# Thinning of loop-entry semaphore waits across the Activation, Vector and Pool streams of the two-layer trunk kernel

A Trainium2 kernel in raw Bass, reviewed for correctness before it was run.

## The reference

~~~python
import math
import jax, jax.numpy as jnp
from jax import lax
import numpy as np
D_MODEL = 1024
BATCH = 1
SEQ = 1024
DEPTH = 2
DEC_BATCH = 1
DEC_SEQ = 64
PAST_LEN = 512
CHUNK = 64
WIDTH_A = 512
WIDTH_B = 512
MIX_WIDTH = WIDTH_A + WIDTH_B
SSM_GROUP_CH = 16
SSM_GROUPS = WIDTH_A // SSM_GROUP_CH
SSM_STATE = 64
POOL_WINDOWS = (2, 4, 8, 16)
POOL_GROUPS = len(POOL_WINDOWS)
POOL_GROUP_CH = WIDTH_B // POOL_GROUPS
POOL_HIST = max(POOL_WINDOWS) - 1
D_FF = 4 * D_MODEL
RMS_EPS = 1e-5
DT_MIN = 1e-3
DT_MAX = 1e-1
kernel_name = "s5_pool_hybrid_stream_step"
def rmsnorm(x, g):
    xf = x.astype(jnp.float32)
    y = xf * lax.rsqrt(jnp.mean(xf * xf, axis=-1, keepdims=True) + RMS_EPS)
    return (y * g.astype(jnp.float32)).astype(x.dtype)
def _scan_op(e1, e2):
    a1, b1 = e1
    a2, b2 = e2
    return a1 * a2, a2 * b1 + b2
def s5_mixer(u, h0, lam_re, lam_im, log_dt, b_re, b_im, c_re, c_im, d, w_glu):
    bsz, L, _ = u.shape
    f32 = jnp.float32
    lam = lax.complex(lam_re.astype(f32), lam_im.astype(f32))
    dt = jnp.exp(log_dt.astype(f32))[:, None]
    lam_dt = lam * dt
    lam_bar = jnp.exp(lam_dt)
    b = lax.complex(b_re.astype(f32), b_im.astype(f32))
    b_bar = ((lam_bar - 1.0) / lam)[..., None] * b
    c = lax.complex(c_re.astype(f32), c_im.astype(f32))
    blk = min(L, CHUNK)
    nblk = L // blk
    ug = u.astype(f32).reshape(bsz, nblk, blk, SSM_GROUPS, SSM_GROUP_CH).transpose(1, 0, 2, 3, 4)
    lam_pow = jnp.exp(lam_dt[None] * jnp.arange(1, blk + 1, dtype=f32)[:, None, None])
    a_elems = jnp.broadcast_to(lam_bar, (bsz, blk, SSM_GROUPS, SSM_STATE))
    def step(h, u_blk):
        bu = jnp.einsum('btgc,gpc->btgp', u_blk.astype(jnp.complex64), b_bar)
        _, hs = lax.associative_scan(_scan_op, (a_elems, bu), axis=1)
        hs = hs + lam_pow[None] * h[:, None]
        y = jnp.einsum('gcp,btgp->btgc', c, hs).real
        return hs[:, -1], y
    h_last, ys = lax.scan(step, h0, ug)
    y = ys.transpose(1, 0, 2, 3, 4).reshape(bsz, L, WIDTH_A)
    y = y + d.astype(f32) * u.astype(f32)
    z = jax.nn.gelu(y)
    out = z * jax.nn.sigmoid(z @ w_glu.astype(f32))
    return out.astype(u.dtype), h_last
def pool_mixer(u, hist, start_pos, w_pool, scale):
    bsz, L, _ = u.shape
    full = jnp.concatenate([hist.astype(u.dtype), u], axis=1)
    ff = full.astype(jnp.float32)
    cs0 = jnp.concatenate([jnp.zeros((bsz, 1, WIDTH_B), jnp.float32), lax.cumsum(ff, axis=1)], axis=1)
    pos = jnp.arange(L) + start_pos
    groups = []
    for k, w in enumerate(POOL_WINDOWS):
        sl = slice(k * POOL_GROUP_CH, (k + 1) * POOL_GROUP_CH)
        wsum = cs0[:, POOL_HIST + 1:POOL_HIST + 1 + L, sl] - cs0[:, POOL_HIST + 1 - w:POOL_HIST + 1 - w + L, sl]
        cnt = jnp.minimum(pos + 1, w).astype(jnp.float32)[None, :, None]
        groups.append(wsum / cnt)
    pooled = jnp.stack(groups, axis=2)
    diff = pooled - u.astype(jnp.float32).reshape(bsz, L, POOL_GROUPS, POOL_GROUP_CH)
    y = jnp.einsum('blkc,kcd->blkd', diff, w_pool.astype(jnp.float32)).reshape(bsz, L, WIDTH_B)
    y = y * scale.astype(jnp.float32)
    new_hist = full[:, -POOL_HIST:]
    return y.astype(u.dtype), new_hist
def trunk_layer(x, h0, pool_hist, start_pos, g_mix, g_ffn, w_in, lam_re, lam_im, log_dt,
                b_re, b_im, c_re, c_im, d, w_glu, w_pool, pool_scale, w_out, w_ff1, w_ff2):
    hn = rmsnorm(x, g_mix)
    proj = hn @ w_in
    u_a = proj[..., :WIDTH_A]
    u_b = proj[..., WIDTH_A:]
    y_a, h_last = s5_mixer(u_a, h0, lam_re, lam_im, log_dt, b_re, b_im, c_re, c_im, d, w_glu)
    y_b, new_hist = pool_mixer(u_b, pool_hist, start_pos, w_pool, pool_scale)
    x = x + jnp.concatenate([y_a, y_b], axis=-1) @ w_out
    hf = rmsnorm(x, g_ffn)
    x = x + jnp.square(jax.nn.relu(hf @ w_ff1)) @ w_ff2
    return x, h_last, new_hist
def setup_inputs(seed: int = 0) -> dict:
    key = jax.random.key(seed)
    ks = jax.random.split(key, 24)
    f32 = jnp.float32
    nrm = lambda k, s, sc: jax.random.normal(k, s, f32) * sc
    n_idx = jnp.arange(SSM_STATE, dtype=f32)
    lam_re = -0.5 + 0.01 * jax.random.normal(ks[5], (DEPTH, SSM_GROUPS, SSM_STATE), f32)
    lam_im = math.pi * n_idx[None, None, :] + 0.01 * jax.random.normal(ks[6], (DEPTH, SSM_GROUPS, SSM_STATE), f32)
    log_dt = jax.random.uniform(ks[7], (DEPTH, SSM_GROUPS), f32, math.log(DT_MIN), math.log(DT_MAX))
    return {
        "x_prompt": nrm(ks[0], (BATCH, SEQ, D_MODEL), 1.0),
        "x_sample": nrm(ks[1], (DEC_BATCH, DEC_SEQ, D_MODEL), 1.0),
        "state_ssm_re": nrm(ks[2], (DEPTH, DEC_BATCH, SSM_GROUPS, SSM_STATE), 0.1),
        "state_ssm_im": nrm(ks[3], (DEPTH, DEC_BATCH, SSM_GROUPS, SSM_STATE), 0.1),
        "state_pool": nrm(ks[4], (DEPTH, DEC_BATCH, POOL_HIST, WIDTH_B), 1.0),
        "g_mix": 1.0 + nrm(ks[8], (DEPTH, D_MODEL), 0.02),
        "g_ffn": 1.0 + nrm(ks[9], (DEPTH, D_MODEL), 0.02),
        "w_in": nrm(ks[10], (DEPTH, D_MODEL, MIX_WIDTH), D_MODEL ** -0.5),
        "ssm_lambda_re": lam_re,
        "ssm_lambda_im": lam_im,
        "ssm_log_dt": log_dt,
        "ssm_b_re": nrm(ks[11], (DEPTH, SSM_GROUPS, SSM_STATE, SSM_GROUP_CH), (2 * SSM_GROUP_CH) ** -0.5),
        "ssm_b_im": nrm(ks[12], (DEPTH, SSM_GROUPS, SSM_STATE, SSM_GROUP_CH), (2 * SSM_GROUP_CH) ** -0.5),
        "ssm_c_re": nrm(ks[13], (DEPTH, SSM_GROUPS, SSM_GROUP_CH, SSM_STATE), (2 * SSM_STATE) ** -0.5),
        "ssm_c_im": nrm(ks[14], (DEPTH, SSM_GROUPS, SSM_GROUP_CH, SSM_STATE), (2 * SSM_STATE) ** -0.5),
        "ssm_d": nrm(ks[15], (DEPTH, WIDTH_A), 1.0),
        "w_glu": nrm(ks[16], (DEPTH, WIDTH_A, WIDTH_A), WIDTH_A ** -0.5),
        "w_pool": nrm(ks[17], (DEPTH, POOL_GROUPS, POOL_GROUP_CH, POOL_GROUP_CH), POOL_GROUP_CH ** -0.5),
        "pool_scale": 1.0 + nrm(ks[18], (DEPTH, WIDTH_B), 0.05),
        "w_out": nrm(ks[19], (DEPTH, MIX_WIDTH, D_MODEL), MIX_WIDTH ** -0.5),
        "w_ff1": nrm(ks[20], (DEPTH, D_MODEL, D_FF), D_MODEL ** -0.5),
        "w_ff2": nrm(ks[21], (DEPTH, D_FF, D_MODEL), D_FF ** -0.5),
        "g_final": 1.0 + nrm(ks[22], (D_MODEL,), 0.02),
    }
def reference(x_prompt, x_sample, state_ssm_re, state_ssm_im, state_pool, g_mix, g_ffn, w_in,
              ssm_lambda_re, ssm_lambda_im, ssm_log_dt, ssm_b_re, ssm_b_im, ssm_c_re, ssm_c_im,
              ssm_d, w_glu, w_pool, pool_scale, w_out, w_ff1, w_ff2, g_final):
    f32 = jnp.float32
    xp = x_prompt
    xs = x_sample
    p_re, p_im, p_pool, s_re, s_im, s_pool = [], [], [], [], [], []
    for l in range(DEPTH):
        lw = (g_mix[l], g_ffn[l], w_in[l], ssm_lambda_re[l], ssm_lambda_im[l], ssm_log_dt[l],
              ssm_b_re[l], ssm_b_im[l], ssm_c_re[l], ssm_c_im[l], ssm_d[l], w_glu[l], w_pool[l],
              pool_scale[l], w_out[l], w_ff1[l], w_ff2[l])
        h0_p = jnp.zeros((xp.shape[0], SSM_GROUPS, SSM_STATE), jnp.complex64)
        hist_p = jnp.zeros((xp.shape[0], POOL_HIST, WIDTH_B), xp.dtype)
        xp, hp_last, hist_p_new = trunk_layer(xp, h0_p, hist_p, 0, *lw)
        p_re.append(hp_last.real)
        p_im.append(hp_last.imag)
        p_pool.append(hist_p_new)
        h0_s = lax.complex(state_ssm_re[l].astype(f32), state_ssm_im[l].astype(f32))
        xs, hs_last, hist_s_new = trunk_layer(xs, h0_s, state_pool[l], PAST_LEN, *lw)
        s_re.append(hs_last.real)
        s_im.append(hs_last.imag)
        s_pool.append(hist_s_new)
    y_prompt = rmsnorm(xp, g_final)
    y_sample = rmsnorm(xs, g_final)
    new_p_ssm_re = jnp.stack(p_re, axis=0)
    new_p_ssm_im = jnp.stack(p_im, axis=0)
    new_p_pool = jnp.stack(p_pool, axis=0)
    new_s_ssm_re = jnp.stack(s_re, axis=0)
    new_s_ssm_im = jnp.stack(s_im, axis=0)
    new_s_pool = jnp.stack(s_pool, axis=0)
    return (y_prompt, y_sample, new_p_ssm_re, new_p_ssm_im, new_p_pool, new_s_ssm_re, new_s_ssm_im, new_s_pool)
_drawn_inputs = setup_inputs
def setup_inputs(seed=0):
    import zlib
    import numpy as np
    out = dict(_drawn_inputs(seed))
    spreads = {}
    factors = {'ssm_lambda_re': 3.14, 'ssm_c_re': 3.127, 'ssm_c_im': 3.169, 'g_final': 2.815}
    for name, (base, spread) in spreads.items():
        noise = np.random.default_rng([zlib.crc32(name.encode()), seed]).standard_normal(out[name].shape)
        drawn = base * np.exp(spread * noise) if base else spread * noise
        out[name] = __import__('jax').numpy.asarray(drawn.astype(out[name].dtype))
    for name, factor in factors.items():
        out[name] = (out[name] * factor).astype(out[name].dtype)
    return out
~~~

## The kernel before

This version passed the check below.

Parts that the change does not touch are left out, as marked.

~~~python
from contextlib import ExitStack
import numpy as np
import concourse.bass as bass
from concourse import mybir
F32 = mybir.dt.float32
F32R = mybir.dt.float32r
ALU = mybir.AluOpType
ACT = mybir.ActivationFunctionType
P = 128
DM = 1024
LAYERS = 2
SEQ, DSEQ = 1024, 64
BLK = 8
JP, JS = SEQ // BLK, DSEQ // BLK
J = JP + JS
T = BLK * J
KD = DM // P
KA = 4
DFF = 4 * DM
GROUPS, CH, ST = 32, 16, 64
GP = GROUPS // 2
EPS = 1e-5
CHUNKS = ((0, 3), (3, 6), (6, 8))
WIDE = 3 * J
B_WIN, B_WOB, B_GLU, B_WOA, B_FF = 0, 8, 12, 14, 18
FFC = DFF // P // KD
NB = B_FF + 2 * KD * FFC
T_WIN, T_POOL, T_WOB, T_GLU, T_WOA, T_FF = 0, 8, 12, 20, 24, 32
NT = T_FF + 2 * KD * FFC
S_SUM1, S_PREP, S_DRIVE, S_SUM2 = 0, 3, 19, 35
NS = 38
NM = 17
C_LRE, C_LIM, C_LDT = 0, 16, 32
C_M = 48
C_BRE = C_M + NM * GP
C_BIM, C_CRE, C_CIM = C_BRE + 256, C_BRE + 512, C_BRE + 768
C_ID = C_BRE + 1024
C_HIST = C_ID + 128
C_RC = C_HIST + 64
NPP = C_RC + 64
L_FFN, L_NEXT, L_SCALE, NLP = 0, 8, 16, 20
D_D, D_INIT, ND = 0, 32, 64
TWO_PI = 6.283185307179586
# ... lines 44 to 46 left out
MAGIC = 12582912.0
def hybrid_trunk(nc, x_in, w_blocks, w_pool, prep_in, gain0, layer_in, dstate_in,
                 y_out, pool_out, ssm_out):
    x_hist = nc.dram_tensor("x_kept", (LAYERS + 1, KD, P, T), F32, kind="Internal").ap()
    ua_dram = nc.dram_tensor("ua_dram", (KA * P, BLK, J), F32, kind="Internal").ap()
    ya_dram = nc.dram_tensor("ya_dram", (KA * P, BLK, J), F32, kind="Internal").ap()
    bt_dram = nc.dram_tensor("bt_dram", (P, GP, 2, P), F32, kind="Internal").ap()
    cy_dram = nc.dram_tensor("cy_dram", (P, GP, 2, P), F32, kind="Internal").ap()
    k_dram = nc.dram_tensor("k_dram", (CH, GROUPS, 240), F32, kind="Internal").ap()
    with ExitStack() as ctx:
        base = ((nc.sbuf_base + 31) // 32) * 32
        words = (nc.sbuf_usable_end - base) // 4
        def at(name, offset, shape, dt=F32):
            assert offset + int(np.prod(shape[1:])) <= words, name
            return nc.alloc_sbuf_tensor_at(name, list(shape), dt, offset=base + 4 * offset)
        def sem(name):
            return ctx.enter_context(nc.semaphore(name))
# ... lines 64 to 67 left out
        H = KD * T
# ... lines 69 to 80 left out
        G = 3 * H
# ... lines 82 to 111 left out
        R = G + 2 * H
# ... lines 113 to 115 left out
        A = R + 6144
# ... lines 117 to 124 left out
        S = A + 3264
# ... lines 126 to 131 left out
        ps = [ctx.enter_context(nc.psum_tensor(f"tile{i}", [P, 3, 512], F32)) for i in range(2)]
        sm = [ctx.enter_context(nc.psum_tensor(f"small{i}", [P, 512], F32)) for i in range(2)]
        raw_landed = [sem(f"raw_landed{i}") for i in range(2)]
        whi_made = sem("whi_made")
        wlo_made = sem("wlo_made")
        tile_done = sem("tile_done")
        tile_free = sem("tile_free")
        small_done = sem("small_done")
        small_free = sem("small_free")
# ... lines 141 to 162 left out
        cy_out = sem("cy_out")
        k_out = sem("k_out")
        zero_set = sem("zero_set")
        k_zero = sem("k_zero")
        ua_out = sem("ua_out")
        ublk_in = sem("ublk_in")
        hist_made = sem("hist_made")
        hist_out_s = sem("hist_out_s")
        diff_made = sem("diff_made")
        wp_in = sem("wp_in")
# ... lines 173 to 179 left out
        pre_p = sem("pre_p")
        scan_v = sem("scan_v")
        st_v = sem("st_v")
        st_p = sem("st_p")
        fin_made = sem("fin_made")
        fin_out = sem("fin_out")
        ya_out = [sem(f"ya_out{i}") for i in range(4)]
        ya_in = [sem(f"ya_in{i}") for i in range(4)]
        gelu_made = sem("gelu_made")
        z_made = sem("z_made")
        zlo_made = sem("zlo_made")
        sig_made = sem("sig_made")
        yah_made = sem("yah_made")
        ya_made = sem("ya_made")
        sq_v = sem("sq_v")
        ghi_made = sem("ghi_made")
        hid_made = sem("hid_made")
        y_made = sem("y_made")
        y_out_s = sem("y_out_s")
        def tile_of(t, m):
            return t[:, bass.ds(m, 1), :].rearrange("p a n -> p (a n)")
        def f32(ap):
            return ap.bitcast(F32)
        def halves(tile, flat, also=()):
            yield (tile[:, 0:2, 0:WIDE], flat[:, 0:2 * WIDE].rearrange("p (c n) -> p c n", c=2),
                   *(a[:, 0:2 * WIDE].rearrange("p (c n) -> p c n", c=2) for a in also))
            yield (tile[:, 2, 0:2 * J], flat[:, 2 * WIDE:T], *(a[:, 2 * WIDE:T] for a in also))
        class Steps:
            def __init__(self, eng, semaphore):
                self.eng, self.sem, self.base, self.n = eng, semaphore, 0, 0
            def __call__(self, ins):
                ins.then_inc(self.sem, 1)
                self.n += 1
            def wait(self):
                self.eng.wait_ge(self.sem, self.base + self.n)
            def enter(self, i, per_turn):
                self.saved = (self.base, self.n)
                self.base, self.n = self.base + self.n + i * per_turn, 0
            def leave(self, turns, per_turn):
                assert self.n == per_turn, (self.n, per_turn)
                self.base, self.n = self.saved[0], self.saved[1] + turns * per_turn
        def quarter(t, q, *rest):
            return t[(slice(None), slice(4 * q, 4 * q + 4), *rest)]
        def rotate(step, tensor_tensor, tmp, q, src, dst, shift, sign, told=None):
            for a, n in ((0, JP - shift), (JP, JS - shift)):
                cos, sin = (quarter(rot[:, i], q, slice(0, n)) for i in range(2))
                re, im = (quarter(src, q, i, slice(a, a + n)) for i in range(2))
                t0, t1 = (tmp[:, i, 0:4 * n].rearrange("p (g j) -> p g j", j=n) for i in range(2))
                for ri, (u, w_, op) in enumerate(((re, im, ALU.subtract if sign > 0 else ALU.add),
                                                  (im, re, ALU.add if sign > 0 else ALU.subtract))):
                    step.wait()
                    step(tensor_tensor(t0, cos, u, ALU.mult))
                    step(tensor_tensor(t1, sin, w_, ALU.mult))
                    step.wait()
                    ins = tensor_tensor(quarter(dst, q, ri, slice(a + shift, a + shift + n)), t0, t1, op)
                    if told is not None and a and ri:
                        ins.then_inc(told, 1)
                    else:
                        step(ins)
        block = ctx.enter_context(nc.Block())
        @block.sync
        def _(sp):
            sp.dma_start(g0[:, :], gain0).then_inc(const_in, 16)
            for s in range(2):
                sp.dma_start(raw[:, s, :], w_blocks[s]).then_inc(raw_landed[s], 16)
            with sp.Fori(1, LAYERS * NB // 2 + 1) as i:
                for s in range(2):
                    b = 2 * i + s
                    sp.wait_ge(wlo_made, b - 1)
# ... lines 249 to 252 left out
        def _(pe):
            def product(tile, slot, half, n_k, xh, xl, ready=None):
                for k in range(n_k):
                    if ready:
                        ready(k)
                    for n, (wt, xt) in enumerate(((whi, xh), (whi, xl), (wlo, xh))):
                        lhs = wt[:, slot, (half * n_k + k) * P:(half * n_k + k + 1) * P]
                        for c, (a, b) in enumerate(CHUNKS):
                            last = pe.matmul(ps[tile][:, c, 0:(b - a) * J], lhs, xt[:, k, a * J:b * J],
                                             start=(k == 0 and n == 0), stop=(k == n_k - 1 and n == 2))
                last.then_inc(tile_done, 1)
            def tile_at(n):
                pe.wait_ge(tile_free, n + 1)
            def block_at(b):
                pe.wait_ge(wlo_made, b + 1)
# ... lines 268 to 276 left out
            with pe.Fori(0, LAYERS) as l:
                LB, LT, LS = l * NB, l * NT, l * NS
# ... lines 279 to 299 left out
                for t in range(KD):
                    tile_at(LT + t)
                    block_at(LB + t)
                    def ready(k):
                        if t == 0:
                            pe.wait_ge(h_made, l * 16 + k + 1)
                        if t == 1 and k == 2:
                            sum_part(S_SUM1, 2, LS, 2 * l)
                    product(t % 2, t % 2, 0, KD, hhi, hlo, ready)
# ... lines 309 to 315 left out
                for i in range(KA):
# ... lines 317 to 319 left out
                    for c, (a, b) in enumerate(CHUNKS):
                        out = ps[i % 2][:, c, 0:(b - a) * J].rearrange("p (t j) -> p t j", j=J)
                        pe.matmul(out[:, :, 0:JP], wp[:, k, :], ub[:, k, a:b, 2:2 + JP], start=True, stop=True)
                        mm = pe.matmul(out[:, :, JP:J], wp[:, k, :], ub[:, k, a:b, JP + 4:J + 4],
                                       start=True, stop=True)
                    mm.then_inc(tile_done, 1)
                def half_blocks(b0, t0, i, xh, xl, ready):
                    block_at(LB + b0 + i)
                    for h in range(2):
                        tile_at(LT + t0 + 2 * i + h)
                        product(h, i % 2, h, KA, xh, xl, ready if i == 0 and h == 0 else None)
                for i in range(4):
                    half_blocks(B_WOB, T_WOB, i, ybh, ybl,
                                lambda k: pe.wait_ge(tile_free, LT + T_POOL + KA + 2))
                    if i == 0:
                        pe.wait_ge(bt_in, 16 * (l + 1))
# ... lines 336 to 376 left out
                for m in range(KD):
                    def ready(k):
                        if m == 0:
                            pe.wait_ge(h_made, l * 16 + 8 + k + 1)
                        if m == 1 and k == 2:
                            sum_part(S_SUM2, 2, LS, 2 * l + 1)
                    ff_tile(m % 2, m, hhi, hlo, ready)
# ... lines 384 to 398 left out
        def _(act):
            act.sem_inc(small_free, 2)
            def split_hi(b, s):
                act.wait_ge(raw_landed[s], 16 * (b + 1))
                act.activation(whi[:, s, :], raw[:, s, :], ACT.Copy).then_inc(whi_made, 1)
            def finish(m, phase_no, gain, keep):
                if m > 2:
                    act.wait_ge(sq_added, 7 * phase_no + m - 2)
                dst = (tr, ts)[m % 2] if m else rms
                act.activation(dst[:, :], x[:, m, :], ACT.Square).then_inc(sq_made, 1)
                act.activation(hhi[:, m, :], x[:, m, :], ACT.Copy, scale=gain[:, m:m + 1]).then_inc(hhi_made, 1)
                if keep is not None:
                    act.dma_start(keep, x[:, m, :]).then_inc(x_kept, 16)
            def roots(s, first):
                for c, (a, b) in enumerate(CHUNKS):
                    act.wait_ge(small_done, first + s + c + 1)
                    act.activation(rms[:, a * J:b * J], sm[(s + c) % 2][:, 0:(b - a) * J], ACT.Sqrt,
                                   scale=1.0 / DM, bias=eps_col[:, :]).then_inc(small_free, 1)
            for m in range(KD):
                act.dma_start(x[:, m, :], x_in[m]).then_inc(x_in_s[m], 16)
            split_hi(0, 0)
            act.wait_ge(const_in, 16)
            for m in range(KD):
                act.wait_ge(x_in_s[m], 16)
                finish(m, 0, g0, x_hist[0, m])
            split_hi(0, 1)
            act.wait_ge(ones_set, 1)
            with act.Fori(0, LAYERS) as l:
                LB, LT, LS = l * NB, l * NT, l * NS
                def ahead(b, t):
                    act.wait_ge(tile_done, LT + t + 1)
                    split_hi(l * (NB // 2) + b // 2 + 1, b % 2)
                def prep(q):
                    s = S_PREP + 4 * q
                    for ri in range(2):
                        act.wait_ge(small_done, LS + s + ri + 1)
                        if ri == 0:
                            act.wait_ge(bt_out, 16 * (l * 4 + q))
                        act.activation(btst[:, :, ri, :], sm[(s + ri) % 2][:, :].rearrange("p (g n) -> p g n", n=P),
                                       ACT.Copy).then_inc(small_free, 1)
                    act.wait_ge(small_free, LS + s + 2 + 2)
                    act.dma_start(bt_dram[:, 4 * q:4 * q + 4, :, :], btst[:, :, :, :]).then_inc(bt_out, 16)
                    for hb in range(2):
                        act.wait_ge(small_done, LS + s + 2 + hb + 1)
                        act.wait_ge(k_out, 16 * (l * 8 + 2 * q + hb))
                        act.activation(kst[:, :, :], sm[(s + hb) % 2][0:CH, :].rearrange("p (g n) -> p g n", n=P),
                                       ACT.Copy).then_inc(small_free, 1)
                        act.wait_ge(small_free, LS + s + 2 + hb + 1 + 2)
                        act.dma_start(k_dram[:, 8 * q + hb:8 * q + 8:2, 112:240], kst[:, :, :]).then_inc(k_out, 16)
                roots(S_SUM1, LS)
                ahead(0, 0)
                act.wait_ge(pp_in, 16 * (l + 1))
                act.activation(pa_q[:, 0, :], pp[:, C_LDT:C_LDT + GP], ACT.Exp).then_inc(prep_a, 1)
                act.wait_ge(prep_v, l * 2 + 1)
                act.activation(pa_mag[:, :, :], pa_mag[:, :, :], ACT.Exp).then_inc(prep_a, 1)
                act.activation(pa_s[:, :, :], pa_r[:, :, :], ACT.Sin).then_inc(prep_a, 1)
                act.activation(pa_k[:, :, :], pa_r[:, :, :], ACT.Sin, scale=0.5).then_inc(prep_a, 1)
                for t in range(1, KD):
                    ahead(t, t)
                    q = {2: 0, 3: 1, 5: 2, 7: 3}.get(t)
                    if q is not None:
                        prep(q)
                act.wait_ge(bt_out, 64 * (l + 1))
                act.wait_ge(k_out, 128 * (l + 1))
                act.wait_ge(cy_out, 128 * (l + 1))
                act.wait_ge(diff_made, l * KA + KA)
                act.wait_ge(lp_in, 16 * (l + 1))
                for i in range(KA):
                    k = KA - 1 - i
                    act.wait_ge(tile_done, LT + T_POOL + i + 1)
                    for pt_, out in halves(ps[i % 2], ybh[:, k, :]):
                        ins = act.activation(out, pt_, ACT.Copy, scale=lp[:, L_SCALE + k:L_SCALE + k + 1])
                    ins.then_inc(ybh_made, 1)
                ahead(B_WOB, T_WOB + 1)
                act.wait_ge(ua_out, 64 * (l + 1))
                for g in range(GP):
                    n = S_DRIVE + g
                    act.wait_ge(small_done, LS + n + 1)
                    act.activation(w[:, g, :, :], sm[n % 2][:, 0:2 * J].rearrange("p (r j) -> p r j", j=J),
# ... lines 478 to 480 left out
                for q in range(4):
                    act.wait_ge(carry_free, l * GP + 4 * q + 4)
                    for tau in range(BLK):
                        act.dma_start(ya_dram[q * P:(q + 1) * P, tau, :].rearrange("(g c) j -> c g j", c=CH),
                                      ublk[CH * tau:CH * tau + CH, 8 * q:8 * q + 8, :]).then_inc(ya_out[q], 16)
                act.wait_ge(fin_made, 4 * (l + 1))
                for q in range(4):
                    act.wait_ge(ya_out[q], 16 * BLK * (l + 1))
# ... lines 489 to 496 left out
                for m in range(KA):
                    act.wait_ge(tile_done, LT + T_GLU + m + 1)
                    for pt_, out in halves(ps[m % 2], (tr, ts)[m % 2][:, :]):
                        ins = act.activation(out, pt_, ACT.Sigmoid)
                    ins.then_inc(sig_made, 1)
                    if m % 2:
                        ahead(B_GLU + m // 2, T_GLU + m)
                    act.wait_ge(tile_free, LT + T_GLU + m + 1 + 2)
                    act.activation(yah[:, m, :], ya[:, m, :], ACT.Copy).then_inc(yah_made, 1)
                for m in range(KD):
                    act.wait_ge(tile_free, LT + T_WOA + m + 1 + 2)
                    finish(m, 2 * l + 1, lp[:, L_FFN:L_FFN + KD], None)
                    if m % 2:
                        ahead(B_WOA + m // 2, T_WOA + m)
                def hidden(n, c, out):
                    act.wait_ge(tile_free, LT + T_FF + 16 * c + n + 1 + 2)
                    act.activation(out, tr[:, :], ACT.Square).then_inc(ghi_made, 1)
                def ahead_ff(c, n, m2, odd):
                    act.wait_ge(tile_done, LT + T_FF + 16 * c + n + 2 * m2 + odd + 1)
                    split_hi(l * (NB // 2) + (B_FF + n) // 2 + 8 * c + m2 + 1, odd)
                roots(S_SUM2, LS)
# ... lines 518 to 529 left out
                for m in range(KD):
                    act.wait_ge(tile_free, LT + T_FF + 16 * (FFC - 1) + 8 + m + 1 + 2)
                    finish(m, 2 * l + 2, lp[:, L_NEXT:L_NEXT + KD], x_hist[bass.ds(l + 1, 1), m].rearrange("a p n -> (a p) n"))
                    ahead_ff(FFC - 1, 8, m // 2, m % 2)
# ... lines 534 to 538 left out
            act.wait_ge(x_kept, 16 * KD * (LAYERS + 1))
            act.wait_ge(hist_out_s, 16 * LAYERS)
            act.wait_ge(fin_out, 16 * LAYERS)
        @block.vector
        def _(v):
            step = Steps(v, dve)
            v.sem_inc(tile_free, 2)
            def split_lo(b, s):
                v.wait_ge(whi_made, b + 1)
# ... lines 548 to 566 left out
            with v.Fori(0, LAYERS) as l:
                LB, LT = l * NB, l * NT
# ... lines 569 to 652 left out
                        src = dst
                    tt(src[:, :, 2:4], src[:, :, 2:4],
                       pp[:, C_RC + 16 * k:C_RC + 16 * k + 16].rearrange("p (t j) -> p t j", j=2), ALU.mult)
                    step.wait()
                    step(v.scalar_tensor_tensor(ub[:, k, :, 2:JP + 2], src[:, :, 2:JP + 2], 0.5 ** (k + 1),
                                                ub[:, k, :, 2:JP + 2], ALU.mult, ALU.subtract))
                    step.wait()
                    v.scalar_tensor_tensor(ub[:, k, :, JP + 4:J + 4], src[:, :, JP + 4:J + 4], 0.5 ** (k + 1),
                                           ub[:, k, :, JP + 4:J + 4], ALU.mult, ALU.subtract).then_inc(diff_made, 1)
                inverse(S_SUM1, l * NS, l * 6)
                for t in range(KD):
                    v.wait_ge(tile_done, LT + t + 1)
                    if t < KA:
                        for pt_, out, r in halves(ps[t % 2], ua[:, t, :], (rms[:, :],)):
                            ins = v.tensor_tensor(out, pt_, r, ALU.mult)
                        ins.then_inc(tile_free, 1)
                    else:
                        k = KD - 1 - t
                        if t == KA:
                            v.wait_ge(x_kept, 16 * KD * (l + 1))
                            step(v.memset(ub[:, :, :, 0:2], 0.0))
                            step(v.tensor_copy(ub[:, :, :, JP + 2:JP + 4].rearrange("p k t j -> p (k t) j"),
                                               pp[:, C_HIST:C_HIST + 64].rearrange("p (a j) -> p a j", j=2)))
                            step(v.memset(s0[:, :, 0:1], 0.0))
                            step(v.memset(s1[:, :, 0:1], 0.0))
                        for ch, (a, b) in (((0, 2), (0, 6)), ((2, 3), (6, 8))):
                            nt = (b - a) // (ch[1] - ch[0])
                            src = ps[t % 2][:, ch[0]:ch[1], 0:nt * J].rearrange("p c (t j) -> p c t j", j=J)
                            r = rms[:, a * J:b * J].rearrange("p (c t j) -> p c t j", t=nt, j=J)
                            dst = ub[:, k, a:b, :].rearrange("p (c t) j -> p c t j", t=nt)
                            for f, g in ((slice(0, JP), slice(2, JP + 2)), (slice(JP, J), slice(JP + 4, J + 4))):
                                ins = v.tensor_tensor(dst[:, :, :, g], src[:, :, :, f], r[:, :, :, f], ALU.mult)
                        ins.then_inc(tile_free, 1)
                        v.wait_ge(tile_free, LT + t + 1 + 2)
                        if t == KA:
                            v.wait_ge(hist_out_s, 16 * l)
                        for n, e in ((0, JP), (1, J + 2)):
                            ins = v.tensor_copy(hist[:, k, :, n, :], ub[:, k, :, e:e + 2])
                        ins.then_inc(hist_made, 1)
                    ahead(t)
                    if t == 0:
                        prep()
                    if t >= KA:
                        pooled(KD - 1 - t)
                for i in range(KA):
                    k = KA - 1 - i
                    v.wait_ge(ybh_made, l * KA + i + 1)
                    for pt_, out, hi in halves(ps[i % 2], ybl[:, k, :], (f32(ybh[:, k, :]),)):
                        ins = v.scalar_tensor_tensor(out, pt_, lp[:, L_SCALE + k:L_SCALE + k + 1], hi,
                                                     ALU.mult, ALU.subtract)
                    ins.then_inc(tile_free, 1)
                def add_to_x(n, m, tile):
                    v.wait_ge(tile_done, LT + n + 1)
                    for pt_, xt in halves(ps[tile], x[:, m, :] if isinstance(m, int) else tile_of(x, m)):
                        ins = v.tensor_tensor(xt, pt_, xt, ALU.add)
                    ins.then_inc(tile_free, 1)
                def wob(m):
                    v.wait_ge(x_back[m], 16 * (l + 1))
                    add_to_x(T_WOB + m, m, m % 2)
                    if m % 2:
                        ahead(B_WOB + m // 2)
                def pre(q):
                    v.wait_ge(small_free, l * NS + S_DRIVE + 4 * q + 4 + 2)
                    rotate(step, v.tensor_tensor, dtmp, q, w, zh, 0, -1)
                def scan(q):
                    step.wait()
                    for g in range(4 * q, 4 * q + 4):
                        for ri in range(2):
                            v.tensor_tensor_scan(w[:, g, ri, 0:JP], rmag[:, g:g + 1].to_broadcast([P, JP]),
                                                      zh[:, g, ri, 0:JP], 0.0, ALU.mult, ALU.add)
# ... lines 723 to 738 left out
                v.wait_ge(small_free, l * NS + S_SUM2 + 2)
                v.wait_ge(hist_out_s, 16 * (l + 1))
                wob(2)
                pre(0)
# ... lines 743 to 765 left out
                for m in range(KA):
                    v.wait_ge(sig_made, l * KA + m + 1)
                    v.tensor_tensor(ya[:, m, :], ya[:, m, :], (tr, ts)[m % 2][:, :], ALU.mult).then_inc(tile_free, 1)
                    if m % 2:
                        ahead(B_GLU + m // 2)
# ... lines 771 to 777 left out
                def hidden(n, c, m, s, hi, lo):
                    v.wait_ge(tile_done, LT + T_FF + n + 1)
                    for pt_, out, r in halves(ps[s], tr[:, :], (rms[:, :],)):
                        ins = v.scalar_tensor_tensor(out, pt_, 0.0, r, ALU.max, ALU.mult)
                    ins.then_inc(tile_free, 1)
                    v.wait_ge(tile_free, LT + T_FF + n + 1 + 2)
                    v.tensor_tensor(ts[:, :], tr[:, :], tr[:, :], ALU.mult).then_inc(sq_v, 1)
                    split_lo(LB + B_FF + n + 2, s)
# ... lines 786 to 797 left out
                    with v.Fori(0, KD // 2) as m2:
                        for odd in range(2):
                            m = 2 * m2 + odd
                            hidden(16 * c + 16 + m, c + 1, m, odd, tile_of(ghi, m), tile_of(glo, m))
                for m in range(KD):
                    n = 16 * (FFC - 1) + 8 + m
                    add_to_x(T_FF + n, m, m % 2)
                    split_lo(LB + B_FF + n + 2, m % 2)
                    low_h(m, l * 16 + 16 + m, lp[:, L_NEXT:L_NEXT + KD])
                step.leave(LAYERS, DVE_STEPS)
            inverse(S_SUM1, LAYERS * NS, LAYERS * 6)
            v.wait_ge(x_kept, 16 * KD * (LAYERS + 1))
            for m in range(KD):
                v.scalar_tensor_tensor(x[:, m, :], x[:, m, :], lp[:, L_NEXT + m:L_NEXT + m + 1], rms[:, :],
                                       ALU.mult, ALU.mult).then_inc(y_made, 1)
        @block.gpsimd
        def _(pool):
            step = Steps(pool, pool_s)
            def add_squares(phase_no):
                for m in range(1, KD):
                    pool.wait_ge(sq_made, 8 * phase_no + m + 1)
                    if m > 1:
                        pool.wait_ge(sq_added, 7 * phase_no + m - 1)
                    pool.tensor_tensor(rms[:, :], rms[:, :], (tr, ts)[m % 2][:, :], ALU.add).then_inc(sq_added, 1)
            pool.wait_ge(zero_set, 1)
            pool.dma_start(k_dram[:, :, 0:112], zero[:, :].unsqueeze(1).broadcast_to([CH, GROUPS, 112])).then_inc(k_zero, 16)
            pool.wait_ge(k_zero, 16)
            add_squares(0)
            with pool.Fori(0, LAYERS) as l:
                step.enter(l, POOL_STEPS)
                def tt(out, a, b, op):
                    step(pool.tensor_tensor(out, a, b, op))
                def of(dram):
                    return dram[bass.ds(l, 1)].rearrange("a p n -> (a p) n")
                pool.wait_ge(tile_done, l * NT)
                pool.wait_ge(h_made, l * 16 + 8)
                pool.sem_inc(pool_passed, 1)
                pool.dma_start(pp[:, :], of(prep_in)).then_inc(pp_in, 16)
                pool.dma_start(lp[:, :], of(layer_in)).then_inc(lp_in, 16)
                pool.wait_ge(sq_added, 14 * l + 7)
                pool.sem_inc(pool_passed, 1)
                pool.dma_start(wp[:, :, :].rearrange("p k d -> p (k d)"), of(w_pool)).then_inc(wp_in, 16)
                pool.wait_ge(prep_v, l * 2 + 2)
                cr = pp[:, C_CRE:C_CRE + 256].rearrange("p (g c) -> p g c", c=CH)
                ci = pp[:, C_CIM:C_CIM + 256].rearrange("p (g c) -> p g c", c=CH)
                for q in range(4):
                    def powers(a, n):
                        return (t[:, a:a + n, 4 * q:4 * q + 4].rearrange("p m g -> p g m").unsqueeze(3)
                                .broadcast_to([P, 4, n, CH]) for t in (pwr, pwi))
                    def many(a, n):
                        return a[:, 4 * q:4 * q + 4, :].unsqueeze(2).broadcast_to([P, 4, n, CH])
                    def products(n):
                        return (pt[:, i, 0:4 * n * CH].rearrange("p (g m c) -> p g m c", m=n, c=CH)
                                for i in range(2))
                    if q:
                        pool.wait_ge(small_done, l * NS + S_PREP + 4 * q - 2)
                    pr, pi = powers(0, BLK)
                    t0, t1 = products(BLK)
                    for ri, (u, w_, op) in enumerate(((bbr, bbi, ALU.subtract), (bbi, bbr, ALU.add))):
                        step.wait()
                        tt(t0, pr, many(u, BLK), ALU.mult)
                        tt(t1, pi, many(w_, BLK), ALU.mult)
                        step.wait()
                        if ri == 0:
                            tt(xq[:, ri, :, :, :], t0, t1, op)
                    pool.tensor_tensor(xq[:, ri, :, :, :], t0, t1, op).then_inc(x_quart, 1)
                    pool.wait_ge(x_quart, l * 4 + q + 1)
                    if q:
                        pool.wait_ge(small_done, l * NS + S_PREP + 4 * q)
# ... lines 867 to 882 left out
                for t in range(KA):
                    pool.wait_ge(tile_free, l * NT + t + 1 + 2)
                    pool.sem_inc(pool_passed, 1)
                    pool.dma_start(ua_dram[t * P:(t + 1) * P].rearrange("a t j -> a (t j)"), ua[:, t, :]).then_inc(ua_out, 16)
# ... lines 887 to 892 left out
                pool.sem_inc(pool_passed, 1)
                pool.dma_start(of(pool_out), hist[:, :, :, :, :].rearrange("p k t n j -> p (k t n j)")).then_inc(hist_out_s, 16)
                pool.wait_ge(tile_done, l * NT + KD)
                pool.wait_ge(bt_out, 64 * (l + 1))
                pool.sem_inc(pool_passed, 1)
# ... lines 898 to 901 left out
                pool.dma_start(cy[:, :, :, :], cy_dram).then_inc(cy_in, 16)
                pool.wait_ge(k_out, 128 * (l + 1))
                pool.sem_inc(pool_passed, 1)
                for tau in range(BLK):
                    a = CH * (BLK - 1 - tau)
                    pool.dma_start(kin[CH * tau:CH * tau + CH, :, :], k_dram[:, :, a:a + P]).then_inc(kin_in, 16)
                pool.wait_ge(tile_free, l * NT + T_POOL + KA + 2)
                pool.sem_inc(pool_passed, 1)
                for m in range(KD):
                    pool.dma_start(x[:, m, :], x_hist[bass.ds(l, 1), m].rearrange("a p n -> (a p) n")).then_inc(x_back[m], 16)
                pool.wait_ge(hist_out_s, 16 * (l + 1))
                pool.sem_inc(pool_passed, 1)
                for i in range(2):
# ... lines 915 to 917 left out
                    step.wait()
                    for a in range(0, GP, 8):
                        g = slice(a, a + 8)
                        t0, t1 = (ptmp[:, i, 0:8 * n].rearrange("p (g j) -> p g j", j=n) for i in range(2))
                        fr, fi = (rot[:, i, g, n - 1:n].broadcast_to([P, 8, n]) for i in range(2))
                        sr, si = (rot[:, i, g, 0:n] for i in range(2))
                        for ri, (u, w_, op) in enumerate(((sr, si, ALU.subtract), (si, sr, ALU.add))):
                            step.wait()
                            tt(t0, u, fr, ALU.mult)
                            tt(t1, w_, fi, ALU.mult)
                            step.wait()
                            if n < JP // 2 or a == 0 or ri == 0:
                                tt(rot[:, ri, g, n:2 * n], t0, t1, op)
                    n *= 2
                pool.tensor_tensor(rot[:, 1, g, JP // 2:JP], t0, t1, ALU.add).then_inc(rot_made, 1)
                pool.wait_ge(rot_made, l + 1)
                pool.wait_ge(small_free, l * NS + S_SUM2 + 2)
                for q in (2, 3):
                    rotate(step, pool.tensor_tensor, ptmp, q, w, zh, 0, -1, pre_p)
                    pool.wait_ge(pre_p, l * 2 + q - 1)
                for q in (2, 3):
                    pool.wait_ge(scan_v, l * 4 + q + 1)
                    rotate(step, pool.tensor_tensor, ptmp, q, w, zh, 1, 1)
                    pool.memset(quarter(zh, q, slice(None), slice(0, 1)), 0.0)
                    for ri in range(2):
                        ins = pool.tensor_copy(quarter(zh, q, ri, slice(JP, JP + 1)),
                                               dd[:, D_INIT + ri * GP + 4 * q:D_INIT + ri * GP + 4 * q + 4].unsqueeze(2))
                    ins.then_inc(st_p, 1)
                    pool.wait_ge(st_p, l * 2 + q - 1)
                for s, (i, j) in enumerate(((JP - 1, JP - 1), (JS - 1, J - 1))):
                    cos, sin = (rot[:, r, :, i:i + 1] for r in range(2))
                    re, im = (w[:, :, r, j:j + 1] for r in range(2))
                    t0, t1 = (ptmp[:, r, 0:GP].unsqueeze(2) for r in range(2))
                    for ri, (u, w_, op) in enumerate(((re, im, ALU.subtract), (im, re, ALU.add))):
                        pool.wait_ge(fin_made, 4 * l + 2 * s + ri)
                        tt(t0, cos, u, ALU.mult)
                        tt(t1, sin, w_, ALU.mult)
                        step.wait()
                        pool.tensor_tensor(fin[:, s, ri, :].unsqueeze(2), t0, t1, op).then_inc(fin_made, 1)
                pool.wait_ge(fin_made, 4 * (l + 1))
                pool.sem_inc(pool_passed, 1)
                pool.dma_start(of(ssm_out), fin[:, :, :, :].rearrange("p s r g -> p (s r g)")).then_inc(fin_out, 16)
                add_squares(2 * l + 1)
                add_squares(2 * l + 2)
                step.leave(LAYERS, POOL_STEPS)
DVE_STEPS = 112
POOL_STEPS = 179
def _frames(xp, xs):
    d = xp.shape[-1]
    a = np.concatenate([xp.reshape(JP, BLK, d), xs.reshape(JS, BLK, d)], axis=0)
    return np.ascontiguousarray(a.transpose(2, 1, 0)).reshape(d // P, P, T)
def _lhs(wt, k0, n_k, m):
    return wt[k0 * P:(k0 + n_k) * P, m * P:(m + 1) * P].reshape(n_k, P, P).transpose(1, 0, 2).reshape(P, n_k * P)
def _pairs(a):
    return np.moveaxis(a.reshape(GP, 2, ST, *a.shape[2:]), 0, 2).reshape(P, GP, *a.shape[2:])
def kernel(**inputs):
    import concourse.bacc as bacc
    from concourse.bass_utils import run_bass_kernel_spmd as run
    a = {k: np.asarray(v) for k, v in inputs.items()}
    f = np.float32
    x_in = _frames(a["x_prompt"][0], a["x_sample"][0])
    blocks = []
    for l in range(LAYERS):
        w_in, w_out, w_glu = a["w_in"][l], a["w_out"][l], a["w_glu"][l]
        blocks += [_lhs(w_in, 0, KD, m) for m in (0, 1, 2, 3, 7, 6, 5, 4)]
        for wt, k0, n in ((w_out, KA, KD), (w_glu, 0, KA), (w_out, 0, KD)):
            blocks += [np.concatenate([_lhs(wt, k0, KA, m), _lhs(wt, k0, KA, m + 1)], 1) for m in range(0, n, 2)]
        for c in range(FFC):
            blocks += [_lhs(a["w_ff1"][l], 0, KD, KD * c + m) for m in range(KD)]
# ... lines 987 to 1001 left out
    for l in range(LAYERS):
# ... lines 1003 to 1015 left out
        dstate[l, :, D_D:D_D + GROUPS] = np.tile(d, (BLK, 1))
# ... lines 1017 to 1022 left out
    args = [nc.dram_tensor(n, v.shape, F32, kind="ExternalInput").ap() for n, v in arrays.items()]
    outs = {"y_t": (KD, P, T), "pool_t": (LAYERS, P, 128), "ssm_t": (LAYERS, P, 64)}
    args += [nc.dram_tensor(n, s, F32, kind="ExternalOutput").ap() for n, s in outs.items()]
# ... lines 1026 to 1036 left out
~~~

## The change

The layer loop runs twice, and several waits at the head of a trip ask only for a count the same engine has already seen in the previous trip, or for zero on the first trip. The change leaves those waits out: in `Steps.wait` when no step has been issued in the trip, on `bt_out` and `k_out` for the first quarter, on `hist_out_s` before the history copy, and on `fin_made` for the first final-state product. The Pool engine's gate before it reloads `pp` and `lp` now waits for `tile_free` in place of `tile_done`, so it also has a real count to wait for on the first trip. Arithmetic, layouts and DMA shapes stay as they were.

~~~diff
--- before.py
+++ after.py
@@ -210,9 +210,10 @@
             def __call__(self, ins):
                 ins.then_inc(self.sem, 1)
                 self.n += 1
             def wait(self):
-                self.eng.wait_ge(self.sem, self.base + self.n)
+                if self.n:
+                    self.eng.wait_ge(self.sem, self.base + self.n)
             def enter(self, i, per_turn):
                 self.saved = (self.base, self.n)
                 self.base, self.n = self.base + self.n + i * per_turn, 0
             def leave(self, turns, per_turn):
@@ -431,17 +432,18 @@
                 def prep(q):
                     s = S_PREP + 4 * q
                     for ri in range(2):
                         act.wait_ge(small_done, LS + s + ri + 1)
-                        if ri == 0:
+                        if ri == 0 and q:
                             act.wait_ge(bt_out, 16 * (l * 4 + q))
                         act.activation(btst[:, :, ri, :], sm[(s + ri) % 2][:, :].rearrange("p (g n) -> p g n", n=P),
                                        ACT.Copy).then_inc(small_free, 1)
                     act.wait_ge(small_free, LS + s + 2 + 2)
                     act.dma_start(bt_dram[:, 4 * q:4 * q + 4, :, :], btst[:, :, :, :]).then_inc(bt_out, 16)
                     for hb in range(2):
                         act.wait_ge(small_done, LS + s + 2 + hb + 1)
-                        act.wait_ge(k_out, 16 * (l * 8 + 2 * q + hb))
+                        if q or hb:
+                            act.wait_ge(k_out, 16 * (l * 8 + 2 * q + hb))
                         act.activation(kst[:, :, :], sm[(s + hb) % 2][0:CH, :].rearrange("p (g n) -> p g n", n=P),
                                        ACT.Copy).then_inc(small_free, 1)
                         act.wait_ge(small_free, LS + s + 2 + hb + 1 + 2)
                         act.dma_start(k_dram[:, 8 * q + hb:8 * q + 8:2, 112:240], kst[:, :, :]).then_inc(k_out, 16)
@@ -683,10 +685,8 @@
                             for f, g in ((slice(0, JP), slice(2, JP + 2)), (slice(JP, J), slice(JP + 4, J + 4))):
                                 ins = v.tensor_tensor(dst[:, :, :, g], src[:, :, :, f], r[:, :, :, f], ALU.mult)
                         ins.then_inc(tile_free, 1)
                         v.wait_ge(tile_free, LT + t + 1 + 2)
-                        if t == KA:
-                            v.wait_ge(hist_out_s, 16 * l)
                         for n, e in ((0, JP), (1, J + 2)):
                             ins = v.tensor_copy(hist[:, k, :, n, :], ub[:, k, :, e:e + 2])
                         ins.then_inc(hist_made, 1)
                     ahead(t)
@@ -828,9 +828,9 @@
                 def tt(out, a, b, op):
                     step(pool.tensor_tensor(out, a, b, op))
                 def of(dram):
                     return dram[bass.ds(l, 1)].rearrange("a p n -> (a p) n")
-                pool.wait_ge(tile_done, l * NT)
+                pool.wait_ge(tile_free, l * NT + 2)
                 pool.wait_ge(h_made, l * 16 + 8)
                 pool.sem_inc(pool_passed, 1)
                 pool.dma_start(pp[:, :], of(prep_in)).then_inc(pp_in, 16)
                 pool.dma_start(lp[:, :], of(layer_in)).then_inc(lp_in, 16)
@@ -948,9 +948,10 @@
                     cos, sin = (rot[:, r, :, i:i + 1] for r in range(2))
                     re, im = (w[:, :, r, j:j + 1] for r in range(2))
                     t0, t1 = (ptmp[:, r, 0:GP].unsqueeze(2) for r in range(2))
                     for ri, (u, w_, op) in enumerate(((re, im, ALU.subtract), (im, re, ALU.add))):
-                        pool.wait_ge(fin_made, 4 * l + 2 * s + ri)
+                        if s or ri:
+                            pool.wait_ge(fin_made, 4 * l + 2 * s + ri)
                         tt(t0, cos, u, ALU.mult)
                         tt(t1, sin, w_, ALU.mult)
                         step.wait()
                         pool.tensor_tensor(fin[:, s, ri, :].unsqueeze(2), t0, t1, op).then_inc(fin_made, 1)
~~~

## The check

The check is the build for the chip, then a run in the instruction-level simulator with its race detector on. The run must end, and the outputs must be finite and agree with the reference within bounds. The ways it can end:

A. it passes
B. a data race: two accesses to the same memory (SBUF, PSUM or DRAM) that nothing orders, a PSUM bank conflict among them
C. a semaphore race: a wait that different increments can meet, or an increment or clear that is not ordered with a wait and can change what the wait sees
D. deadlock or hang: instructions wait on each other for ever, whether the build finds the cycle, the simulator stops, or the run times out
E. NaN or inf turns up in an output or on the way
F. wrong values: finite, but they differ from the reference by more than the check allows
G. a read of memory that was never written or still holds another tile's data, or an access out of bounds
H. the build refuses the kernel: no space, an operand or instruction that the hardware rules do not allow, or a check of the builder such as low-precision accumulation
I. the chip stops the program with an error

## The review, before the run

Every edit is a wait removed or replaced, so values can change only through lost ordering. For each removed wait the question is whether its engine already holds the same fact.

**`Steps.wait` with `n == 0`.** This is the riskiest edit. `enter` sets `base` to all earlier steps and `n` to 0, so the old wait asked for every step of the previous trip. The Trainium skill's "VectorE: DVE Perf Modes" and "GPSIMD Engine Reference" pages say program order alone does not make a same-engine read-after-write safe on Vector, nor order the Pool cores against each other, so a substitute is needed.

- Pool: the first `step.wait()` of a trip comes before `tt(t0, pr, many(u, BLK), ALU.mult)` at q = 0. In the previous trip the last steps are the two `tt` calls of the `fin` loop at s = 1, ri = 1. A `step.wait()` at the full count follows them, which equals the next trip's `base + 0`. No Pool step is visible before the loop. The dropped wait is redundant.
- Vector: its last visible steps precede the feed-forward part. There `hidden` runs `v.wait_ge(tile_free, LT + T_FF + n + 1 + 2)` on Vector's own later increment. Waiting on the last of several Vector instructions is how this kernel already orders the earlier ones, as in the `ub` writes before the `hist` copy. On trip 0, `prep()` runs after `v.wait_ge(tile_done, LT + t + 1)`. That count needs `h_made` from Vector's `low_h`, so pre-loop work up to the last `low_h` is covered too. Once n > 0 the wait value still includes `base`.

**`bt_out` at q = 0.** The old value was 64·l. The Activation engine ran `act.wait_ge(bt_out, 64 * (l + 1))` in the trip before, so `btst` is free. On trip 0 the value was 0.

**`k_out` at q = 0, hb = 0.** The old value was 128·l. The previous trip ends its preparation with `act.wait_ge(k_out, 128 * (l + 1))`. Later DMAs from `kst` are still serialised one at a time, since every other (q, hb) keeps its wait.

**`hist_out_s` before the `hist` copy.** The old value was 16·l. Vector waits `v.wait_ge(hist_out_s, 16 * (l + 1))` before `wob(2)` in every trip, so layer 0's outgoing DMA has landed before layer 1 rewrites `hist`.

**`fin_made` at s = 0, ri = 0.** The old value was 4·l, and Pool waited `4 * (l + 1)` before the outgoing `fin` DMA. The `ptmp` reuse after the last `rotate` rests on the `st_p` wait, as before. Protection of `fin` against its own DMA was never given by `fin_made`.

**Pool gate, `tile_done` to `tile_free`.** The gate guards `pp`, `lp` and `wp` before their reload.
- NT = 32 + 2·8·4 = 96 tiles: 8 + 4 + 8 + 4 + 8 + 64. Vector releases each once, after an initial `v.sem_inc(tile_free, 2)`.
- On trip 0 the wait is for 2, met by that increment. On trip 1 it is 98, reached only after the last `add_to_x`.
- That `add_to_x` waits `tile_done` at LT + 32 + 63 + 1 = LT + 96, so all earlier PE reads are ordered through Vector.
- `h_made >= l * 16 + 8` remains and comes later still. `low_h` follows `add_to_x`, and its dependence on `hhi` should cover Activation's reads of `lp`.
- No cycle arises, because Vector's tail in layer 0 needs nothing Pool issues after this gate. All visible `tile_free` increments come from Vector, so no competing increment meets the wait.

**Build, values, memory.** The new conditions test Python integers at trace time. Step counts are unchanged, so `DVE_STEPS` and `POOL_STEPS` still match their assertions. No tile, bank, offset, operand or dtype changes.

The least trusted place is a possible `n == 0` skip on Vector, because `prep` and the tail of its recurrence are left out. A self-wait on `tile_free` late in each trip closes that suspicion.

Chances: A 92, B 4, C 1, D 1, E 0.3, F 0.7, G 0.5, H 0.4, I 0.1.

Forecast: A

## The result

The version passed the check.

## Which parts matter

Each of these was run through the same check:

- the change without its part at lines 214 to 214 (from `self.eng.wait_ge(self.sem, self.base + self.n)`) of the kernel before: passed the check
- the change without its part at lines 443 to 443 (from `act.wait_ge(k_out, 16 * (l * 8 + 2 * q + hb))`) of the kernel before: passed the check
- the change without its part at lines 832 to 832 (from `pool.wait_ge(tile_done, l * NT)`) of the kernel before: passed the check

## Why

Apart from `Steps.wait` on Vector, whose lines are partly left out, the removed waits ask for counts that the same engine has already waited for earlier in code order, or for zero. On trip 1 the replaced gate asks for a count that its engine already knows through another chain.

**`bt_out` and `k_out` at the first quarter.** Each trip issues 4 DMAs from `btst` and 8 from `kst`, so the counts grow by 64 and 128. On trip 1 the dropped waits would ask for `16 * (1 * 4 + 0)` = 64 and `16 * (1 * 8 + 0)` = 128. The Activation engine met both on trip 0 at `act.wait_ge(bt_out, 64 * (l + 1))` and `act.wait_ge(k_out, 128 * (l + 1))`. A guard of `if q:` on `k_out` would have been a slip. At q = 0, hb = 1 the staging tile `kst` would then be rewritten while the DMA of hb = 0 might still read it (not run).

**`hist_out_s`.** On trip 1 the old wait was for 16. Vector passes `v.wait_ge(hist_out_s, 16 * (l + 1))` before `wob(2)` on trip 0, so the outgoing DMA has landed. Had that later wait been removed too, a longer chain would still have given the order: Pool's own `pool.wait_ge(hist_out_s, 16 * (l + 1))`, then `sq_added`, then the Activation engine's `x_kept` DMAs, which Vector waits for at t = KA (not run).

**`fin_made`.** On trip 1 the old wait was for 4. Pool met it at `pool.wait_ge(fin_made, 4 * (l + 1))` on trip 0. The guard `if s or ri` keeps the three waits inside a trip.

**`Steps.wait` with `n == 0` on Pool.** The last two steps of a Pool trip are the `tt` calls at s = 1, ri = 1. A `step.wait()` follows them at the full count of the trip, which is the value the first wait of the next trip would ask for. Without that last wait, the skip would have rested on other waits further down.

**`Steps.wait` with `n == 0` on Vector.** The visible steps lie well before the feed-forward part. There `hidden` waits `v.wait_ge(tile_free, LT + T_FF + n + 1 + 2)` on a later Vector instruction. The kernel relies on the same pattern elsewhere: only the last piece in `halves` carries `ins.then_inc(tile_free, 1)`. `prep` and parts of the recurrence are left out, so the first waiter and the last step of a Vector trip cannot be named.

**The Pool gate.** NT is 32 + 64 = 96, so trip 1 waits for `tile_free` at 98. On trip 0 the Activation engine waits for 32 + 16·3 + 8 + 7 + 1 + 2 = 98 before `finish(7, 2, ...)`, and that Square raises `sq_made` to 24. In code order Pool runs `add_squares(2 * l + 2)` before the next trip's gate, and its m = 7 turn waits for `sq_made` at 8·2 + 7 + 1 = 24. So on trip 1 the gate is already met when Pool reaches it. There it can neither stall nor lose order. On trip 0 the count 2 comes from `v.sem_inc(tile_free, 2)`. Without the `+ 2`, trip 1 would wait for 96 and read as two tiles short, though the `sq_made` chain would still order the reload (not run).

**What the runs say.** The full change passed. It also passed with the old `Steps.wait`, the old `k_out` wait or the old `tile_done` gate restored. Each of the three therefore works in either form with the rest of the change in place. The `bt_out`, `hist_out_s` and `fin_made` parts were not run apart.

**Not settled.** A wait on `fin_out` inside the layer loop, which would protect `fin` on trip 1 against its own outgoing DMA of trip 0, is not in the printed lines. The change does not touch it, and the race detector raised nothing.

## On a chip

The Trainium skill's "VectorE: DVE Perf Modes" and "GPSIMD Engine Reference" pages say that program order alone does not make a same-engine read-after-write safe on Vector, nor order the Pool cores against each other. So on a chip the skipped `Steps.wait` entry on Pool rests on the self-wait named above, which the code shows. Nothing shown says whether the simulator models that staleness.

## The review in hindsight

The forecast was right. The deciding step was to translate each dropped wait into its trip-1 value and find the line of the previous trip where the same engine had already waited for that value: 64 for `bt_out`, 128 for `k_out`, 16 for `hist_out_s`, 4 for `fin_made`, and the full step count for Pool.

The treatment of the Pool gate was correct but stopped early. It leaned on "its dependence on `hhi` should cover Activation's reads of `lp`", which depends on left-out lines. A fully printed chain closes most of it: `sq_made` at 24 follows the Activation engine's wait for `tile_free` at 98, and Pool waits for that `sq_made` in `add_squares` before it reaches the gate.

Naming the possible Vector skip as the least trusted place was fair, since that is the part the printed lines support least.

## What to carry to other kernels

When a loop-entry wait is removed, write out its value on the first trip and on each later one. Check that the first is zero or already met, and for each later one find the line in the previous trip where the same engine already waited for at least that value. When a gate moves to another semaphore, recount from the initial increment, check that the new count comes after every access the old one covered, and check that what it waits for does not need anything the waiter issues after it. When a self-wait on Vector or Pool is skipped, check that some other completion wait stands in its place wherever a later instruction uses the earlier one's output, because the skill pages say program order is not enough for a read-after-write on Vector or across the Pool cores.
